# A change to a kernel

A Trainium2 kernel in Tile for eight cores. Each change is traced through the code before it is run; then its result is given, and at the end why.

## The inputs

From the reference program:

~~~python
D_MODEL = 2048
BATCH = 1
SEQ = 256
DEPTH = 1
CHUNK = 64
EPS = 1e-6
GLA_HEADS = 4
GLA_WIDTH = D_MODEL // 2
GLA_DV = GLA_WIDTH // GLA_HEADS
GLA_DK = GLA_DV // 2
GLA_QK = GLA_HEADS * GLA_DK
GLA_GATE_RANK = 16
GLA_TAU = 16.0
MLSTM_HEADS = 4
MLSTM_WIDTH = D_MODEL - GLA_WIDTH
MLSTM_DV = MLSTM_WIDTH // MLSTM_HEADS
MLSTM_DK = MLSTM_DV // 2
MLSTM_QK = MLSTM_HEADS * MLSTM_DK
CONV_WIDTH = 4
IN_SPLITS = (GLA_QK, GLA_QK, GLA_WIDTH, GLA_WIDTH, GLA_GATE_RANK,
             MLSTM_QK, MLSTM_QK, MLSTM_WIDTH, MLSTM_WIDTH, MLSTM_HEADS, MLSTM_HEADS)
IN_COLS = sum(IN_SPLITS)
PEER_HEADS = 8
N_KEYS = 128
N_EXPERTS = N_KEYS * N_KEYS
PEER_QDIM = 256
PEER_TOPK = 16
PEER_BLOCK = 128
PLE_DIM = 256
kernel_name = "hybrid_gla_mlstm_peer_ple"
_drawn_inputs = setup_float32
def setup_float32(seed: int = 0) -> dict:
    key = jax.random.key(0)
    ks = jax.random.split(key, 24)
    f32 = jnp.float32
    def nrm(k, shape, scale):
        return jax.random.normal(k, shape, f32) * scale
    def gain(k, shape):
        return 1.0 + 0.02 * jax.random.normal(k, shape, f32)
    return {
        "x": nrm(ks[0], (BATCH, SEQ, D_MODEL), 1.0),
        "p": nrm(ks[1], (DEPTH, BATCH, SEQ, PLE_DIM), 1.0),
        "norm_mix": gain(ks[2], (DEPTH, D_MODEL)),
        "w_in": nrm(ks[3], (DEPTH, D_MODEL, IN_COLS), D_MODEL ** -0.5),
        "gla_gate_up": nrm(ks[4], (DEPTH, GLA_GATE_RANK, GLA_QK), GLA_GATE_RANK ** -0.5),
        "gla_gate_bias": nrm(ks[5], (DEPTH, GLA_QK), 0.1),
        "gla_norm": gain(ks[6], (DEPTH, GLA_WIDTH)),
        "mlstm_conv_w": nrm(ks[7], (DEPTH, CONV_WIDTH, 2 * MLSTM_QK), CONV_WIDTH ** -0.5),
        "mlstm_conv_b": nrm(ks[8], (DEPTH, 2 * MLSTM_QK), 0.02),
        "mlstm_igate_bias": nrm(ks[9], (DEPTH, MLSTM_HEADS), 0.1),
        "mlstm_fgate_bias": 3.0 + 3.0 * jax.random.uniform(ks[10], (DEPTH, MLSTM_HEADS), f32),
        "mlstm_norm": gain(ks[11], (DEPTH, MLSTM_WIDTH)),
        "w_out": nrm(ks[12], (DEPTH, GLA_WIDTH + MLSTM_WIDTH, D_MODEL), (GLA_WIDTH + MLSTM_WIDTH) ** -0.5),
        "norm_ffn": gain(ks[13], (DEPTH, D_MODEL)),
        "peer_query": nrm(ks[14], (DEPTH, D_MODEL, PEER_HEADS * PEER_QDIM), D_MODEL ** -0.5),
        "peer_sub_keys": nrm(ks[15], (DEPTH, PEER_HEADS, 2, N_KEYS, PEER_QDIM // 2), (PEER_QDIM // 2) ** -0.5),
        "peer_u": nrm(ks[16], (DEPTH, N_EXPERTS, D_MODEL), D_MODEL ** -0.5),
        "peer_v": nrm(ks[17], (DEPTH, N_EXPERTS, D_MODEL), 0.5),
        "norm_ple": gain(ks[18], (DEPTH, D_MODEL)),
        "w_ple": nrm(ks[19], (DEPTH, PLE_DIM, D_MODEL), PLE_DIM ** -0.5),
        "w_ple_gate": nrm(ks[20], (DEPTH, D_MODEL, D_MODEL), D_MODEL ** -0.5),
        "norm_final": gain(ks[21], (D_MODEL,)),
    }
def setup_float32(seed=0):
    import zlib
    import numpy as np
    out = dict(_drawn_inputs(seed))
    spreads = {}
    factors = {'gla_norm': 24.06,
     'mlstm_conv_b': 3.103,
     'mlstm_igate_bias': 64.0,
     'mlstm_norm': 26.463,
     'norm_ple': 200.0,
     'norm_final': 21.194,
     'norm_ffn': 9.271}
    for name, (base, spread) in spreads.items():
        noise = np.random.default_rng([zlib.crc32(name.encode()), seed]).standard_normal(out[name].shape)
        drawn = base * np.exp(spread * noise) if base else spread * noise
        out[name] = __import__('jax').numpy.asarray(drawn.astype(out[name].dtype))
    for name, factor in factors.items():
        out[name] = (out[name] * factor).astype(out[name].dtype)
    return out
def setup_inputs():
    return {k: jnp.asarray(v).astype(jnp.bfloat16) for k, v in setup_float32(0).items()}
~~~

## The kernel

This version passes the check below. Parts that the changes do not touch are left out, as marked.

~~~python
from contextlib import ExitStack
import concourse.bass as bass
from concourse import mybir
from concourse.masks import make_identity
BF = mybir.dt.bfloat16
F32 = mybir.dt.float32
I32 = mybir.dt.int32
ACT = mybir.ActivationFunctionType
ALU = mybir.AluOpType
ALL = ("core_a", "core_b", "hbm")
GROUPS = [list(range(8))]
EPS = 1e-6
DUMP = None
def input_shard_spec():
    return {
        "w_out": (None, None, ALL),
        "norm_ffn": (None, ALL),
        "norm_ple": (None, ALL),
        "norm_final": (ALL,),
        "peer_query": (None, None, ALL),
        "peer_sub_keys": (None, ALL, None, None, None),
        "peer_u": (None, ALL, None),
# ... lines 23 to 26 left out
def kernel(tc, ins, outs):
# ... lines 28 to 32 left out
    def dump(name, ap, shape, dt):
        if DUMP is not None:
            d = nc.dram_tensor("dbg_" + name, shape, dt)
            nc.sync.dma_start(out=d.ap() if hasattr(d, "ap") and callable(d.ap) else d[:], in_=ap)
    with tc.manual_schedule(), tc.sbuf_pool(name="sb", bufs=1) as sb, tc.psum_pool(name="ps", bufs=1) as ps:
# ... lines 38 to 41 left out
        def mm(name="mm", cols=512):
            return ps.tile([128, cols], F32, name=name, tag="mm", bufs=4)
        def trp(n, parts=128):
            return ps.tile([128, n, 128], BF, name="trp", tag="tr", bufs=2)
        def rst_of(dst, ssum, scale):
            nc.scalar.activation(dst, ssum, ACT.Ln, scale=scale, bias=epsc[:dst.shape[0], :])
            nc.scalar.activation(dst, dst, ACT.Exp, scale=-0.5)
        nc.scalar.preload_act_table_set("natural_log_exp_and_others")
        vm = s1p.tile([16, 128], BF, name="vm")
        nc.scalar.dma_start(out=vm[:], in_=ins["norm_mix"][0].rearrange("(k p) -> k p", p=128))
        ident = sb.tile([128, 128], BF, name="ident")
        make_identity(nc, ident[:])
        ident_f = sb.tile([128, 128], F32, name="ident_f")
        nc.vector.tensor_copy(ident_f[:], ident[:])
        ones_bf = sb.tile([128, 128], BF, name="ones_bf")
        nc.vector.memset(ones_bf[:], 1.0)
        ones_f = sb.tile([128, 128], F32, name="ones_f")
        nc.vector.memset(ones_f[:], 1.0)
        epsc = sb.tile([128, 1], F32, name="epsc")
        nc.vector.memset(epsc[:], EPS)
        mhalf = sb.tile([128, 1], F32, name="mhalf")
        nc.vector.memset(mhalf[:], -0.5)
        x = ins["x"][0]
        xt = sx.tile([128, 2, 2048], BF, name="xt")
# ... lines 66 to 68 left out
        wq = s1p.tile([128, 16, 128], BF, name="wq")
        wk = s1p.tile([128, 16, 128], BF, name="wk")
        wv = s1p.tile([128, 16, 256], BF, name="wv")
        wg = s1p.tile([128, 16, 256], BF, name="wg")
        wl = s1p.tile([128, 16, 16], BF, name="wl")
# ... lines 74 to 81 left out
        vs = s1p.tile([10, 128], BF, name="vs")
        vn = s1p.tile([6, 128], BF, name="vn")
        brow = s1p.tile([128, 8], BF, name="brow")
        gup = s1p.tile([17, 128], BF, name="gup")
# ... lines 86 to 95 left out
        gnG = s1p.tile([128, 256], BF, name="gnG")
        gnM = s1p.tile([128, 256], BF, name="gnM")
        nc.sync.dma_start(out=gnG[:], in_=ins["gla_norm"][:, bass.ds(hd * 256, 256)].to_broadcast([128, 256]))
        nc.sync.dma_start(out=gnM[:], in_=ins["mlstm_norm"][:, bass.ds(hd * 256, 256)].to_broadcast([128, 256]))
        xs = s1p.tile([128, 2, 256], BF, name="xs")
        nc.sync.dma_start(out=xs[:], in_=x.rearrange("(a p) c -> p a c", p=128)[:, :, bass.ds(pid * 256, 256)])
        wo = sb.tile([128, 16, 256], BF, name="wo", tag="wo")
        nc.sync.dma_start(out=wo[:], in_=ins["w_out"][0].rearrange("(k p) c -> p k c", p=128))
        ptk = sb.tile([128, 2, 256], BF, name="ptk")
        nc.sync.dma_start(out=ptk[:], in_=ins["p"][0][0].rearrange("(a p) c -> p a c", p=128))
        sk = sb.tile([128, 2, 128], BF, name="sk")
        nc.sync.dma_start(out=sk[:], in_=ins["peer_sub_keys"][0][0].rearrange("a n d -> n a d"))
        wpl = sb.tile([128, 2, 256], BF, name="wpl")
        nc.sync.dma_start(out=wpl[:], in_=ins["w_ple"][0].rearrange("(k p) c -> p k c", p=128))
        NPE = 2
        ust = []
        def load_u(eng, e, lo=0, hi=2048):
            if len(ust) == e:
                ust.append(sb.tile([128, 2048], BF, name="ust", tag="ust", bufs=2))
            eng.dma_start(out=ust[e][:, lo:hi], in_=ins["peer_u"][0][e * 128:(e + 1) * 128, lo:hi])
        load_u(nc.sync, 0)
        wqy = sb.tile([128, 16, 256], BF, name="wqy")
        def load_wqy(eng, h):
            eng.dma_start(out=wqy[:, h * 8:h * 8 + 8, :], in_=ins["peer_query"][0].rearrange("(k p) c -> p k c", p=128)[:, h * 8:h * 8 + 8, :])
        load_wqy(nc.sync, 0)
        v0t = sb.tile([128, 16, 256], BF, name="v0t")
        pv = ins["peer_v"][0].rearrange("(e p) c -> p e c", p=128)
        tri = s1p.tile([128, 256], F32, name="tri")
        SC = 128.0 ** -0.5
# ... lines 125 to 127 left out
        mbig = s1p.tile([128, 256], F32, name="mbig")
# ... lines 129 to 131 left out
        io_i = sb.tile([128, 128], I32, name="io_i")
        nc.gpsimd.iota(io_i[:], [[1, 128]], base=0, channel_multiplier=0)
        io_b = sb.tile([128, 128], BF, name="io_b")
        code = sb.tile([128, 69], I32, name="code")
# ... lines 136 to 141 left out
        def warm(n, tag="sm"):
            w_ = mm("warm", 128) if tag == "mm" else ps.tile([128, 128], F32, name="warm", tag="sm", bufs=2)
            for _ in range(n):
                nc.tensor.matmul(w_[:, :], ident[:], ones_bf[:], start=True, stop=True)
        gTb = s1p.tile([32, 256], BF, name="gTb")
        nc.vector.memset(gTb[:], 1.0)
        warm(16)
        vmp = ps.tile([128, 16], BF, name="vmp", tag="sm", bufs=2)
        nc.tensor.transpose(vmp[:], vm[:], ident[:16, :16])
        vmt = sb.tile([128, 16], F32, name="vmt")
        nc.vector.tensor_copy(vmt[:], vmp[:])
        xnT = s1p.tile([128, 16, 256], BF, name="xnT")
        sst = sb.tile([128, 2], F32, name="sst")
        rst = sb.tile([128, 2], F32, name="rst")
        xsq = sx.tile([128, 2048], BF, name="xsq")
# ... lines 157 to 167 left out
        rX = s1p.tile([128, 256], F32, name="rX")
        gk_p = ps.tile([128, 2, 16], F32, name="gk_p", tag="sm", bufs=2)
        def gates_tok(tt):
            for k in range(16):
                nc.tensor.matmul(gk_p[:, tt, :], xnT[:, k, tt * 128:(tt + 1) * 128], wl[:, k, :], start=k == 0, stop=k == 15)
        qpad = s1p.tile([128, 260], BF, name="qpad")
        kpad = s1p.tile([128, 260], BF, name="kpad")
        nc.gpsimd.memset(qpad[:, 0:4], 0.0)
        nc.gpsimd.memset(kpad[:, 0:4], 0.0)
        vtp = ps.tile([128, 10], BF, name="vtp", tag="sm", bufs=2)
        nc.tensor.transpose(vtp[:], vs[:], ident[:10, :10])
        vh = s1p.tile([128, 10], F32, name="vh")
        q_p = mm("q_p", 256)
        def proj_h(p_, w, lo, hi):
            for k in range(lo, hi):
                nc.tensor.matmul(p_[:, :], w[:, k, :], xnT[:, k, :], start=k == 0, stop=k == 15)
        proj_h(q_p, wq, 0, 8)
        gates_tok(0)
        dgf = [sb.tile([128, 128], F32, name="dgf", tag="dgf", bufs=2) for _ in range(2)]
# ... lines 187 to 189 left out
        r_p = ps.tile([128, 256], F32, name="r_p", tag="sm", bufs=2)
# ... lines 191 to 193 left out
        gates_tok(1)
        proj_h(q_p, wq, 12, 16)
        gk = s1p.tile([128, 2, 16], F32, name="gk")
        nc.vector.tensor_copy(vh[:], vtp[:])
        dg = s1p.tile([128, 8, 128], BF, name="dg")
        for w in range(8):
            nc.gpsimd.tensor_scalar(dg[:, w, :], ident[:], vh[:, w:w + 1], None, ALU.mult)
        gsel = s1p.tile([128, 2, 2], F32, name="gsel")
        for c in range(2):
# ... lines 203 to 205 left out
        nc.vector.tensor_tensor(qpad[:, 4:260], q_p[:, :], rX[:], ALU.mult)
        k_p = mm("k_p", 256)
        proj_h(k_p, wk, 0, 3)
        v1 = s1p.tile([128, 2, 257], BF, name="v1")
        nc.gpsimd.memset(v1[:, :, 256:257], 1.0)
        sg = s1p.tile([128, 2, 256], F32, name="sg")
        pre = s1p.tile([128, 2, 256], F32, name="pre")
        def evac_k(k_p):
            nc.vector.tensor_tensor(kpad[:, 4:260], k_p[:, :], rX[:], ALU.mult)
        def proj_t(w, tt, name, p_=None, lo=0, hi=16):
            p_ = mm(name, 256) if p_ is None else p_
            for k in range(lo, hi):
                nc.tensor.matmul(p_[:, 0:256], xnT[:, k, tt * 128:(tt + 1) * 128], w[:, k, :], start=k == 0, stop=k == 15)
            return p_
        def evac_v(v_p, tt):
            nc.scalar.activation(v1[:, tt, 0:256], v_p[:, :], ACT.Copy, scale=rst[:, tt:tt + 1])
        def gate_pre(g_p, tt):
            nc.vector.tensor_scalar(pre[:, tt, :], g_p[:, :], rst[:, tt:tt + 1], -80.0, ALU.mult, ALU.max)
            sigm(sg[:, tt, :], pre[:, tt, :])
        def sigm(dst, src):
            nc.scalar.activation(dst, src, ACT.Exp, scale=-1.0)
            nc.scalar.activation(dst, dst, ACT.Ln, bias=1.0)
            nc.scalar.activation(dst, dst, ACT.Exp, scale=-1.0)
        y = s1p.tile([128, 2, 256], BF, name="y")
        yscr = s1p.tile([128, 256], F32, name="yscr")
        ssy = sb.tile([128, 2], F32, name="ssy")
        yT = s1p.tile([128, 2, 2, 128], BF, name="yT")
        def y_transpose(tt):
            t = ps.tile([128, 2, 128], BF, name="yt_p", tag="sm", bufs=2)
            for f in range(2):
                nc.tensor.transpose(t[:, f, :], y[:, tt, f * 128:(f + 1) * 128], ident[:])
            nc.vector.tensor_copy(yT[:, tt].rearrange("p f t -> p (f t)"), t[:].rearrange("p a t -> p (a t)"))
        h1 = sb.tile([128, 2, 2, 128], F32, name="h1")
        xg = s1p.tile([128, 2, 2, 128], F32, name="xg")
        vt = sb.tile([128, 6], F32, name="vt")
        def residual():
            t = ps.tile([128, 4, 128], BF, name="xt_p", tag="sm", bufs=2)
            for tt in range(2):
                for f in range(2):
                    nc.tensor.transpose(t[:, tt * 2 + f, :], xs[:, tt, f * 128:(f + 1) * 128], ident[:])
            vnp = ps.tile([128, 6], BF, name="vnp", tag="sm", bufs=2)
            nc.tensor.transpose(vnp[:], vn[:], ident[:6, :6])
            nc.scalar.copy(h1[:].rearrange("p a f t -> p (a f t)"), t[:].rearrange("p a t -> p (a t)"))
            nc.scalar.copy(vt[:], vnp[:])
        oy = s1p.tile([128, 2, 256], F32, name="oy")
        def residual_gain():
            nc.vector.tensor_tensor(xg[:], h1[:], vt[:, 0:2].unsqueeze(1).unsqueeze(3).to_broadcast([128, 2, 2, 128]), ALU.mult)
        UT = [sb.tile([128, 16, 256], BF, name="uta", tag="uta", bufs=4) for _ in range(NPE // 2)]
        def pe_transpose(e):
            for step in pe_transpose_steps(e):
                step()
        def pe_transpose_steps(e):
            ts = []
            def tr(h):
                ts.append(trp(8))
                for k in range(8):
                    d = h * 8 + k
                    nc.tensor.transpose(ts[h][:, k, :], ust[e][:, d * 128:(d + 1) * 128], ident[:])
            def ev(h):
                dst = UT[e // 2][:, h * 8:h * 8 + 8, (e % 2) * 128:(e % 2) * 128 + 128]
                if h == 0:
                    nc.vector.tensor_copy(dst, ts[h][:])
                else:
                    nc.scalar.copy(dst, ts[h][:])
            return [lambda: tr(0), lambda: tr(1), lambda: ev(0), lambda: ev(1)]
        def transposed(src, dst):
            t = trp(4)
            for tt in range(2):
                for f in range(2):
                    nc.tensor.transpose(t[:, tt * 2 + f, :], src[:, tt, f * 128:(f + 1) * 128], ident[:])
            nc.vector.tensor_copy(dst[:].rearrange("p a f t -> p (a f t)"), t[:].rearrange("p a t -> p (a t)"))
        p1x.close()
        with tc.If(ty < 1) as cmp:
            with tc.sbuf_pool(name="arm", bufs=1) as sa:
                gT_p = ps.tile([16, 256], F32, name="gT_p", tag="sm", bufs=2)
                for c in range(2):
                    nc.tensor.matmul(gT_p[:, c * 128:(c + 1) * 128], gk[:, c, :], dgf[c][:], start=True, stop=True)
                nc.scalar.copy(gTb[0:16, :], gT_p[:])
                proj_h(k_p, wk, 3, 7)
                z_p = mm("z_p", 256)
                nc.tensor.matmul(z_p[:, :], gup[:], gTb[0:17, :], start=True, stop=True)
                proj_h(k_p, wk, 7, 16)
                la = sa.tile([128, 256], F32, name="la")
                az = sa.tile([128, 256], F32, name="az")
# ... lines 290 to 293 left out
                b = sa.tile([128, 256], F32, name="b")
                nc.vector.tensor_tensor_scan(out=b[:], data0=la[:], data1=la[:], initial=0.0, op0=ALU.add, op1=ALU.bypass)
                b3 = b[:].rearrange("p (i l) -> p i l", l=32)
                eq = sa.tile([128, 8, 32], F32, name="eq")
# ... lines 298 to 300 left out
                dk = sa.tile([128, 1536], F32, name="dk")
                kd = sa.tile([128, 1536], BF, name="kd")
                kk = sa.tile([128, 1536], BF, name="kk")
# ... lines 304 to 312 left out
                evac_k(k_p)
                v_p = [proj_t(wv, tt, "v_p") for tt in range(2)]
                for tt in range(2):
                    evac_v(v_p[tt], tt)
                g0 = proj_t(wg, 0, "g_p", None, 0, 4)
                qd = sa.tile([128, 256], BF, name="qd")
                nc.vector.tensor_tensor(qd[:], eq[:].rearrange("p i l -> p (i l)"), qpad[:, 4:260], ALU.mult)
                nc.vector.tensor_tensor(kk[:, 0:512].rearrange("p (a n) -> p a n", a=4),
                                        kd[:, 0:512].rearrange("p (a n) -> p a n", a=4),
# ... lines 322 to 326 left out
                s0 = mm("s0", 256)
                s1 = mm("s1", 128)
                for i in range(8):
                    nc.tensor.matmul(s0[:, 32 * i:32 * i + 32], kk[:, offs[i]:offs[i] + 128], qd[:, 32 * i:32 * i + 32],
                                     start=True, stop=True)
                    if i >= 4:
                        nc.tensor.matmul(s1[:, 32 * (i - 4):32 * (i - 4) + 32], kk[:, offs[i] + 128:offs[i] + 256],
                                         qd[:, 32 * i:32 * i + 32], start=True, stop=True)
                p0 = sa.tile([128, 256], BF, name="p0")
                p1 = sa.tile([128, 128], BF, name="p1")
                nc.vector.tensor_tensor(p0[:], s0[:, :], tri[:], ALU.mult)
                nc.vector.tensor_tensor(p1[:], s1[:, :], tri[:, 0:128], ALU.mult)
                proj_t(wg, 0, "g_p", g0, 4, 12)
                op2 = mm("o_p", 512)
                op = [op2[:, 0:256], op2[:, 256:512]]
                nc.tensor.matmul(op[0], p0[:, 0:128], v1[:, 0, 0:256], start=True, stop=True)
                nc.tensor.matmul(op[1], p0[:, 128:256], v1[:, 0, 0:256], start=True, stop=False)
                nc.tensor.matmul(op[1], p1[:], v1[:, 1, 0:256], start=False, stop=True)
                proj_t(wg, 0, "g_p", g0, 12, 16)
                for tt in range(2):
                    nc.scalar.activation(yscr[:], op[tt], ACT.Square, accum_out=ssy[:, tt:tt + 1])
                rst_of(ssy[:], ssy[:], 1.0 / 256)
                gate_pre(g0, 0)
                g1 = proj_t(wg, 1, "g_p")
                def y_gain(tt):
                    nc.vector.scalar_tensor_tensor(out=oy[:, tt, :], in0=op[tt], scalar=ssy[:, tt:tt + 1],
                                                   in1=gnG[:], op0=ALU.mult, op1=ALU.mult)
                def y_silu(tt):
                    nc.vector.tensor_tensor(oy[:, tt, :], oy[:, tt, :], pre[:, tt, :], ALU.mult)
                def y_out(tt):
                    nc.vector.tensor_tensor(y[:, tt, :], oy[:, tt, :], sg[:, tt, :], ALU.mult)
# ... lines 358 to 369 left out
                y_transpose(1)
                st[2]()
                st[3]()
                warm(16)
        with cmp.Else():
            with tc.sbuf_pool(name="arm2", bufs=1) as sa:
                if_p = ps.tile([128, 512], F32, name="if_p", tag="tr", bufs=2)
# ... lines 377 to 380 left out
                proj_h(k_p, wk, 3, 16)
                lf = sa.tile([128, 256], F32, name="lf")
                af = sa.tile([128, 256], F32, name="af")
# ... lines 384 to 388 left out
                fc = sa.tile([128, 256], F32, name="fc")
                nc.vector.tensor_tensor_scan(out=fc[:], data0=lf[:], data1=lf[:], initial=0.0, op0=ALU.add, op1=ALU.bypass)
                c_p = ps.tile([128, 512], F32, name="c_p", tag="tr", bufs=2)
# ... lines 392 to 396 left out
                qkc = sa.tile([128, 512], F32, name="qkc")
# ... lines 398 to 400 left out
                ec = sa.tile([128, 512], F32, name="ec")
                sigm(ec[:], qkc[:])
                evac_v(v_p[0], 0)
                aa = sa.tile([128, 256], F32, name="aa")
                nc.vector.tensor_tensor(aa[:], if_p[:, 0:256], fc[:], ALU.subtract)
                cm = sa.tile([128, 256], F32, name="cm")
                nc.vector.tensor_tensor_scan(out=cm[:], data0=aa[:], data1=aa[:], initial=0.0, op0=ALU.max, op1=ALU.bypass)
                mrow = sa.tile([128, 256], F32, name="mrow")
                col = sa.tile([128, 4], F32, name="col")
                dscr = sa.tile([128, 2, 128], F32, name="dscr")
                wx = sa.tile([128, 384], F32, name="wx")
                nc.gpsimd.tensor_tensor(wx[:, 0:256], cm[:], mbig[:], ALU.add)
                nc.gpsimd.tensor_tensor(wx[:, 256:384], cm[:, 128:256], mbig[:, 0:128], ALU.add)
                def diag(n, src, tt):
                    nc.vector.tensor_tensor_reduce(out=dscr[:, tt, :], in0=src[:, tt * 128:(tt + 1) * 128], in1=ident[:], scale=1.0, scalar=0.0,
                                                   op0=ALU.mult, op1=ALU.add, accum_out=col[:, 2 * n + tt:2 * n + tt + 1])
# ... lines 417 to 419 left out
                qks = sa.tile([128, 512], BF, name="qks")
# ... lines 421 to 426 left out
                s0 = mm("s0", 256)
                s1 = mm("s1", 128)
                nc.tensor.matmul(s0[:, :], qks[:, 256:384], qks[:, 0:256], start=True, stop=True)
                nc.tensor.matmul(s1[:, :], qks[:, 384:512], qks[:, 128:256], start=True, stop=True)
                proj_t(wv, 1, "v_p", v_p[1], 12, 16)
                evac_v(v_p[1], 1)
                p0 = sa.tile([128, 256], BF, name="p0")
                p1 = sa.tile([128, 128], BF, name="p1")
                nc.vector.scalar_tensor_tensor(out=p0[:], in0=s0[:, :], scalar=SC, in1=wx[:, 0:256], op0=ALU.mult, op1=ALU.mult)
                nc.vector.scalar_tensor_tensor(out=p1[:], in0=s1[:, :], scalar=SC, in1=wx[:, 256:384], op0=ALU.mult, op1=ALU.mult)
                g = [ps.tile([128, 512], F32, name="g%d_p" % tt, tag="tr", bufs=2)[:, 0:256] for tt in range(2)]
                proj_t(wg, 0, "g_p", g[0], 0, 5)
                op = [mm("o_p%d" % tt, 257) for tt in range(2)]
                nc.tensor.matmul(op[0][:, :], p0[:, 0:128], v1[:, 0, :], start=True, stop=True)
# ... lines 441 to 444 left out
                dn = sa.tile([128, 2], F32, name="dn")
                dn2 = sa.tile([128, 2], F32, name="dn2")
# ... lines 447 to 460 left out
                def y_out(tt):
                    nc.vector.tensor_tensor(y[:, tt, :], oy[:, tt, :], sg[:, tt, :], ALU.mult)
# ... lines 463 to 475 left out
        HF = [128, 8, 256]
        yA = [sb.tile(HF, BF, name="yA%d" % tt) for tt in range(2)]
        hgA = sb.tile([128, 2, 8, 256], BF, name="hgA")
        sA1 = sb.tile([8, 2, 128], F32, name="sA1")
        pT = sb.tile([128, 2, 2, 128], BF, name="pT")
        ple = sb.tile([128, 2, 256], F32, name="ple")
        kT = sb.tile([128, 2, 128], BF, name="kT")
        def sender(cc):
            def bcast(i, dst, src, **kw):
                inc = cc.remote_dma_broadcast_einops(dst, src, remote_sem=cc.sems[i], **kw)
                cc.wait_inc(cc.sems[i], inc, acquire=[dst])
            return bcast
        def ssq_send(bcast, sqt, n, ssrc, i_s, dst_s):
            s_p = ps.tile([128, 128], F32, name="s_p", tag="sm", bufs=2)
            for f in range(2):
                nc.tensor.matmul(s_p[:, :n], ones_bf[:], sqt[:, f, :n], start=f == 0, stop=f == 1)
            nc.scalar.copy(ssrc, s_p[0:1, :n])
            bcast(i_s, dst_s, ssrc, repeat="R p f -> S (R p) f")
        def gain_send(bcast, acc, gcol, base, hg, i_h, dst_h):
            for f in range(2):
                nc.vector.scalar_tensor_tensor(out=hg[:, f], in0=acc[:, f], scalar=vt[:, gcol + f:gcol + f + 1], in1=base[:, f],
                                               op0=ALU.mult, op1=ALU.add)
            bcast(i_h, dst_h, hg.rearrange("p f t -> p (f t)"), repeat="R p f -> S p R f")
        def squares(h, n):
            sqt = sb.tile([128, 2, 128], BF, name="sqt", tag="sqt", bufs=3)
            nc.scalar.activation(sqt[:, :, :n], h, ACT.Square)
            return sqt
        with tc.collective(replica_groups=GROUPS, shared_outs=[yA[0][:], yA[1][:], hgA[:], sA1[:]], sems=6) as cc:
# ... lines 504 to 510 left out
            hg = s1p.tile([128, 2, 2, 128], BF, name="hg")
            ss1 = sb.tile([1, 2, 128], F32, name="ss1")
# ... lines 513 to 527 left out
            warm(12)
            wgt = sb.tile([128, 16, 256], BF, name="wo", tag="wo")
            pg = ins["w_ple_gate"][0].rearrange("(k p) c -> p k c", p=128)
            qqs = []
            def query(tt, mid=None):
                qq = mm("qq", 256)
                for a in range(2):
                    if a and mid:
                        mid()
                    for k in range(16):
                        nc.tensor.matmul(qq[:, a * 128:(a + 1) * 128], wqy[:, k, a * 128:(a + 1) * 128],
                                         hgA[:, tt, k // 2, (k % 2) * 128:(k % 2) * 128 + 128], start=k == 0, stop=k == 15)
                qqs.append(qq)
            query(0, lambda: ssq_send(bcast, sq[1], 128, ss1[:, 1, :], 5, sA1[:, 1, :]))
            pe_transpose(1)
# ... lines 543 to 545 left out
        def dma_transposes(lo, hi):
            for e in range(lo, hi, 2):
                if e < 8:
                    UT.append(sb.tile([128, 16, 256], BF, name="uta", tag="uta", bufs=4))
                else:
                    UT.append(s2.tile([128, 16, 256], BF, name="utb", tag="utb", bufs=4))
                nc.sync.dma_start_transpose(out=UT[e // 2][:], in_=ins["peer_u"][0][e * 128:(e + 2) * 128, :])
        dma_transposes(NPE, 10)
        nc.sync.dma_start(out=v0t[:, 0:8, :], in_=pv[:, 0:8, 0:256])
        def hgk(k):
            return hgA[:, :, k // 2, (k % 2) * 128:(k % 2) * 128 + 128]
        rB = s2.tile([128, 256], F32, name="rB")
        qhi = s2.tile([128, 2, 2, 128], BF, name="qhi")
        qlo = s2.tile([128, 2, 2, 128], BF, name="qlo")
        qf = s2.tile([128, 2, 2, 128], F32, name="qf")
        Ga = s2.tile([128, 16, 256], BF, name="Ga")
        L = s2.tile([128, 2, 48], BF, name="L")
        LT = s2.tile([16, 3, 256], BF, name="LT")
        query(1)
        t = trp(2)
        for a in range(2):
            nc.tensor.transpose(t[:, a, :], sk[:, a, :], ident[:])
        nc.vector.tensor_copy(kT[:].rearrange("p a n -> p (a n)"), t[:].rearrange("p a n -> p (a n)"))
        nc.vector.tensor_copy(io_b[:], io_i[:])
        rb_p = ps.tile([128, 256], F32, name="rb_p", tag="sm", bufs=2)
        nc.tensor.matmul(rb_p[:, :], ones_f[0:8, :], sA1[:].rearrange("r a t -> r (a t)"), start=True, stop=True)
        rst_of(rB[:], rb_p[:, :], 1.0 / 2048)
        for tt in range(2):
            rb2 = rB[:, tt * 128:(tt + 1) * 128].unsqueeze(1).to_broadcast([128, 2, 128])
            nc.vector.tensor_tensor(qf[:, tt], qqs[tt][:, :].rearrange("p (a t) -> p a t", a=2), rb2, ALU.mult)
            nc.scalar.copy(qhi[:, tt], qf[:, tt])
        for tt in range(2):
            nc.vector.tensor_tensor(qlo[:, tt], qf[:, tt], qhi[:, tt], ALU.subtract)
        def scores(tt):
            sc_p = ps.tile([128, 256], F32, name="sc_p", tag="sm", bufs=2)
            for a in range(2):
                for n, qx in enumerate((qhi, qlo)):
                    nc.tensor.matmul(sc_p[:, a * 128:(a + 1) * 128], qx[:, tt, a, :], kT[:, a, :], start=n == 0, stop=n == 1)
            return sc_p
        def routing(tt, sc_p):
            sp = s2.tile([128, 2, 128], F32, name="sp", tag="sp", bufs=2)
            tv = s2.tile([128, 2, 16], F32, name="tv", tag="tv", bufs=2)
            for a in range(2):
                yield nc.vector.scalar_tensor_tensor(
                    out=sp[:, a, :].bitcast(I32), in0=sc_p[:, a * 128:(a + 1) * 128].bitcast(I32), scalar=-128,
                    in1=io_i[:], op0=ALU.bitwise_and, op1=ALU.bitwise_or)
            for a in range(2):
                yield nc.vector.max(tv[:, a, 0:8], sp[:, a, :])
            for a in range(2):
                yield nc.vector.match_replace(sp[:, a, :], tv[:, a, 0:8], sp[:, a, :], -3e38)
            for a in range(2):
                yield nc.vector.max(tv[:, a, 8:16], sp[:, a, :])
            cand = s2.tile([128, 69], F32, name="cand", tag="cand", bufs=2)
            for (o, a0, na, nb) in ((0, 0, 2, 16), (32, 2, 3, 5), (47, 5, 11, 2)):
                yield nc.vector.tensor_tensor(cand[:, o:o + na * nb].rearrange("p (a b) -> p a b", a=na),
                                              tv[:, 0, a0:a0 + na].unsqueeze(2).to_broadcast([128, na, nb]),
                                              tv[:, 1, 0:nb].unsqueeze(1).to_broadcast([128, na, nb]), ALU.add)
            yield nc.vector.scalar_tensor_tensor(out=cand[:].bitcast(I32), in0=cand[:].bitcast(I32), scalar=-256,
                                                 in1=code[:], op0=ALU.bitwise_and, op1=ALU.bitwise_or)
            ki = s2.tile([128, 2, 16], I32, name="ki", tag="ki", bufs=2)
            top = s2.tile([128, 16], F32, name="top", tag="top", bufs=2)
            yield nc.vector.max(top[:, 0:8], cand[:])
            yield nc.vector.match_replace(cand[:], top[:, 0:8], cand[:], -3e38)
            yield nc.vector.max(top[:, 8:16], cand[:])
            nm = s2.tile([128, 1], F32, name="nm", tag="nm", bufs=2)
            yield nc.vector.tensor_scalar(nm[:], top[:, 0:1], -1.0, None, ALU.mult)
            ex = s2.tile([128, 16], F32, name="ex", tag="ex", bufs=2)
            zs = s2.tile([128, 1], F32, name="zs", tag="zs", bufs=2)
            nc.scalar.activation(ex[:], top[:], ACT.Exp, bias=nm[:], accum_out=zs[:])
            yield nc.vector.tensor_scalar(ki[:], tv[:].bitcast(I32), 127, None, ALU.bitwise_and)
            ab = s2.tile([128, 2, 16], I32, name="ab", tag="ab", bufs=2)
            yield nc.vector.tensor_scalar(ab[:, 0, :], top[:].bitcast(I32), 4, 15, ALU.logical_shift_right, ALU.bitwise_and)
            yield nc.vector.tensor_scalar(ab[:, 1, :], top[:].bitcast(I32), 15, None, ALU.bitwise_and)
            oh = s2.tile([128, 2, 16, 16], F32, name="oh", tag="oh", bufs=2)
            for a in range(2):
                yield nc.vector.tensor_tensor(oh[:, a], ab[:, a, :].unsqueeze(2).to_broadcast([128, 16, 16]),
                                              io_i[:, 0:16].unsqueeze(1).to_broadcast([128, 16, 16]), ALU.is_equal)
            if tt:
                kf = s2.tile([128, 2, 16], F32, name="kf")
                nc.vector.tensor_copy(kf[:], ki[:])
                yield None
                yield nc.gpsimd.tensor_tensor(oh[:], oh[:], kf[:].unsqueeze(2).to_broadcast([128, 2, 16, 16]), ALU.mult)
            else:
                for a in range(2):
                    yield nc.vector.tensor_tensor(oh[:, a], oh[:, a], ki[:, a, :].unsqueeze(1).to_broadcast([128, 16, 16]), ALU.mult)
            with nc.allow_low_precision("small integers"):
                nc.vector.tensor_reduce(L[:, tt, 0:32], oh[:].rearrange("p a s r -> p (a s) r"), axis=mybir.AxisListType.X, op=ALU.add)
            yield nc.vector.reciprocal(zs[:], zs[:])
            yield nc.vector.tensor_scalar(L[:, tt, 32:48], ex[:], zs[:], None, ALU.mult)
        def l_transpose(tt):
            lt_p = ps.tile([16, 3, 128], BF, name="lt_p", tag="sm", bufs=2)
            for v in range(3):
                nc.tensor.transpose(lt_p[:, v, :], L[:, tt, v * 16:(v + 1) * 16], ident[:])
            nc.vector.tensor_copy(LT[:, :, tt * 128:(tt + 1) * 128], lt_p[:])
        a_ps = {}
        def act_mm(e):
            a_ps[e] = mm("a_p", 256)
            for k in range(16):
                nc.tensor.matmul(a_ps[e][:, :].rearrange("p (a t) -> p a t", a=2), UT[e // 2][:, k, (e % 2) * 128:(e % 2) * 128 + 128],
                                 hgk(k), start=k == 0, stop=k == 15)
        def act_evac(e):
            nc.vector.tensor_tensor(Ga[:, e, :], a_ps[e][:, :], rB[:], ALU.mult)
        def act_gelu(e):
            nc.scalar.activation(Ga[:, e, :], Ga[:, e, :], ACT.Gelu_apprx_tanh)
        act_mm(0)
        pair = [routing(tt, scores(tt)) for tt in range(2)]
        def route(n):
            for _ in range(n):
                for r in pair:
                    next(r, None)
        act_evac(0)
        route(6)
        act_mm(1)
        act_evac(1)
        route(4)
        act_mm(2)
        route(6)
        act_mm(3)
        act_evac(2)
        route(20)
        act_mm(4)
        act_mm(5)
        for tt in range(2):
            l_transpose(tt)
        act_evac(3)
        act_evac(4)
        vv, vld = [v0t], []
        def load_v(eng, c, h, after=9):
            if len(vv) == c:
                if c < 5:
                    vv.append(sb.tile([128, 16, 256], BF, name="uta", tag="uta", bufs=4))
                else:
                    vv.append(s2.tile([128, 16, 256], BF, name="utb", tag="utb", bufs=4))
            ld = eng.dma_start(out=vv[c][:, h * 8:h * 8 + 8, :], in_=pv[:, h * 8:h * 8 + 8, c * 256:(c + 1) * 256])
            if len(vld) >= after and after < 9:
                tc.add_manual_dep(ld.ins, vld[-after].ins.name, mybir.DependencyInfo(mybir.DependencyClass.Sync, mybir.DependencyReason.DATA),
                                  reason="keeps the DMA queue short for the exchanges")
            vld.append(ld)
        transposed(ptk, pT)
        act_mm(6)
        lsA = sb.tile([128, 3, 32], BF, name="lsA")
# ... lines 687 to 692 left out
        for tt in range(2):
            pl_p = ps.tile([128, 2, 128], F32, name="pl_p", tag="sm", bufs=2)
# ... lines 695 to 702 left out
        WD = s2.tile([128, 128, 32], BF, name="WD", tag="big8", bufs=1)
        def onehots(g4):
            ohA = s2.tile([128, 4, 128], BF, name="ohA", tag="ohA", bufs=3)
            ohB = s2.tile([128, 4, 128], BF, name="ohB", tag="ohB", bufs=3)
            sl = slice(g4 * 4, g4 * 4 + 4)
            nc.vector.tensor_tensor(ohA[:], lsA[:, 0, sl].unsqueeze(2).to_broadcast([128, 4, 128]),
                                    io_b[:].unsqueeze(1).to_broadcast([128, 4, 128]), ALU.is_equal)
            for q in range(4):
                eng = nc.gpsimd if g4 % 2 and q < 3 else nc.vector
                t = g4 * 4 + q
                eng.tensor_scalar(ohB[:, q, :], io_b[:], lsA[:, 1, t:t + 1], lsA[:, 2, t:t + 1], ALU.is_equal, ALU.mult)
            return ohA, ohB
        def dense_w(g4, oh):
            w_p = ps.tile([128, 512], F32, name="w_p", tag="tr", bufs=2)
            for q in range(4):
                nc.tensor.matmul(w_p[:, q * 128:(q + 1) * 128], oh[1][:, q, :], oh[0][:, q, :], start=True, stop=True)
            nc.scalar.copy(WD[:, :, g4 * 4:g4 * 4 + 4].rearrange("p i q -> p q i"), w_p[:, :].rearrange("p (q i) -> p q i", q=4))
# ... lines 720 to 732 left out
        hpA = [sb.tile([128, 8, 256], BF, name="ust", tag="ust", bufs=2) for _ in range(2)]
        WA = sb.tile([128, 8, 512], BF, name="WA")
        sA2 = sb.tile([8, 256], F32, name="sA2")
        sA3 = sb.tile([8, 256], F32, name="sA3")
        with tc.collective(replica_groups=GROUPS, sems=16,
# ... lines 738 to 747 left out
            for h in range(2):
                nc.sync.dma_start(out=wgt[:, h * 8:h * 8 + 8, :], in_=pg[:, h * 8:h * 8 + 8, :])
            def weigh(tt, lo, hi):
                ge = Ga[:, lo:hi, tt * 128:(tt + 1) * 128].rearrange("p e (r t) -> p e r t", r=4)
                we = WA[:, tt * 4:tt * 4 + 4, lo * 32:hi * 32].rearrange("p r (e t) -> p e r t", e=hi - lo)
                nc.vector.tensor_tensor(ge, ge, we, ALU.mult)
# ... lines 754 to 766 left out
            TG = [(0, 128), (128, 80), (208, 48)]
            LAST = 2
            def part_of(buf, off, n):
                return buf[:].rearrange("p r f -> p (r f)")[:, off:off + 16 * n].rearrange("p (r f) -> p r f", r=8)
# ... lines 771 to 775 left out
            part = [s2.tile([128, 8, 2, n], BF, name="part%d" % g) for g, (t0, n) in enumerate(TG)]
            hp = [s2.tile([128, 2, n], BF, name="hp%d" % g) for g, (t0, n) in enumerate(TG)]
            ss2 = sb.tile([1, 256], F32, name="ss2")
            ss3 = sb.tile([1, 256], F32, name="ss3")
            h1v = [h1[:, 0], h1[:, 1, :, 0:80], h1[:, 1, :, 80:128]]
            dgv = s2.tile([128, 2, 128], BF, name="dgv")
            for f in range(2):
                nc.gpsimd.tensor_scalar(dgv[:, f], ident[:], vt[:, 4 + f:5 + f], None, ALU.mult)
            h1g = s2.tile([128, 2, 208], F32, name="h1g")
            for g in range(2):
                t0, n = TG[g]
                for f in range(2):
                    nc.gpsimd.tensor_scalar(h1g[:, f, t0:t0 + n], h1v[g][:, f], vt[:, 2 + f:3 + f], None, ALU.mult)
            def v_chunks(g, lo, hi):
                t0, n = TG[g]
                for c in range(lo, hi):
                    f_p = ps.tile([128, 2, n], F32, name="f_p", tag="mm", bufs=4)
                    for f in range(2):
                        for e in range(16):
                            nc.tensor.matmul(f_p[:, f, :], vv[c][:, e, f * 128:(f + 1) * 128], Ga[:, e, t0:t0 + n],
                                             start=e == 0, stop=e == 15)
                    if c % 2:
                        nc.vector.tensor_copy(part[g][:, c], f_p[:])
                    else:
                        nc.scalar.copy(part[g][:, c], f_p[:])
                if hi == 8:
                    bcast(1 + g, fA[g], part[g][:].rearrange("p c f t -> p c (f t)"), rearrange="R p S f -> S p R f")
            h2p, sqs, col, rB2, gt, h3g = {}, {}, {}, {}, {}, {}
            rp, rps = {}, {}
            def reduce_h1(g):
# ... lines 806 to 808 left out
                else:
                    r_p = ps.tile([128, 2, n], F32, name="rs_p", tag="sm", bufs=2)
# ... lines 811 to 817 left out
            def reduce(g):
# ... lines 819 to 821 left out
                sqs[g] = sb.tile([128, 2, 128], BF, name="sqt", tag="sqt", bufs=3)
                h2p[g] = s2.tile([128, 2, n], F32, name="h2p_%d" % g)
# ... lines 824 to 836 left out
            def reduce_tail(g):
                t0, n = TG[g]
                if g == LAST:
                    for f in range(2):
                        nc.vector.tensor_tensor(h2p[g][:, f], rp[g][f][:], ple[:, f, t0:t0 + n], ALU.add)
                else:
                    nc.vector.tensor_tensor(h2p[g][:], rps[g], h1v[g], ALU.add)
                    nc.scalar.activation(sqs[g][:, :, :n], h2p[g][:], ACT.Square)
                    nc.vector.tensor_tensor(h2p[g][:], h2p[g][:], ple[:, :, t0:t0 + n], ALU.add)
            def send_ssq2(g):
                t0, n = TG[g]
                ssq_send(bcast, sqs[g], n, ss2[:, t0:t0 + n], 7 + g, sA2[:, t0:t0 + n])
            def column(src, g, name):
                t0, n = TG[g]
                c_p = ps.tile([n, 1], F32, name=name, tag="sm", bufs=2)
                nc.tensor.matmul(c_p[:, :], src[:, t0:t0 + n], ones_f[0:8, 0:1], start=True, stop=True)
                cl = s2.tile([n, 1], F32, name="col", tag="col", bufs=6)
                nc.vector.tensor_scalar(cl[:], c_p[:], 1.0 / 2048, EPS, ALU.mult, ALU.add)
                nc.gpsimd.tensor_tensor(cl[:], cl[:], mhalf[0:n, :], ALU.pow)
                return cl
            def gate_mm(g, lo, hi):
                t0, n = TG[g]
                if lo == 0:
                    gt[g] = ps.tile([128, 2, n], F32, name="gt_p", tag="tr", bufs=2)
                for i in range(lo, hi):
                    f, k = i // 16, i % 16
                    nc.tensor.matmul(gt[g][:, f, :], wgt[:, k, f * 128:(f + 1) * 128],
                                     hA[g][:, k // 2, (k % 2) * n:(k % 2) * n + n], start=k == 0, stop=k == 15)
            def gate_col(g):
                col[g] = column(sA2, g, "c2_p")
            diag = {}
            def gate_diag(g):
                t0, n = TG[g]
                diag[g] = sb.tile([n, n], F32, name="dgf2", tag="dgf2", bufs=2)
                nc.vector.tensor_scalar(diag[g][:], ident[0:n, 0:n], col[g][:, 0:1], None, ALU.mult)
            def gate_row(g):
                t0, n = TG[g]
                rB2[g] = ps.tile([128, n], F32, name="r2_p", tag="sm", bufs=2)
                nc.tensor.matmul(rB2[g][:, :], ones_f[0:n, :], diag[g][:], start=True, stop=True)
            def gate_apply(g):
                t0, n = TG[g]
                h3 = h3g[g] = s2.tile([128, 2, n], BF, name="h3_%d" % g)
                sqs[g] = sb.tile([128, 2, 128], BF, name="sqt", tag="sqt", bufs=3)
                gs = [s2.tile([128, n], F32, name="gs", tag="gs", bufs=4) for _ in range(2)]
                rBs = s2.tile([128, n], F32, name="rBs", tag="rBs", bufs=2)
# ... lines 882 to 890 left out
            def final_send(g):
                t0, n = TG[g]
                t = ps.tile([n, 2, 128], F32, name="o_p", tag="tr", bufs=2)
                for f in range(2):
                    nc.tensor.matmul(t[:, f, :], h3g[g][:, f, :], dgv[:, f, :], start=True, stop=True)
                osl = s2.tile([n, 256], BF, name="osl", tag="osl", bufs=2)
                nc.vector.tensor_copy(osl[:], t[:].rearrange("p a c -> p (a c)"))
                bcast(10 + g, oA[g], osl[:], repeat="R p f -> S p R f")
                ssq_send(bcast, sqs[g], n, ss3[:, t0:t0 + n], 13 + g, sA3[:, t0:t0 + n])
            rc = {}
            def final_rstd(g):
                t0, n = TG[g]
                if g < LAST:
                    rc[g] = column(sA3, g, "c3_p")
                else:
                    c_p = ps.tile([n, 1], F32, name="c4_p", tag="sm", bufs=2)
                    nc.tensor.matmul(c_p[:, :], sA3[:, t0:t0 + n], ones_f[0:8, 0:1], start=True, stop=True)
                    rc[g] = s2.tile([n, 1], F32, name="col", tag="col", bufs=6)
                    rst_of(rc[g][:], c_p[:], 1.0 / 2048)
            def store(g):
                t0, n = TG[g]
                of = s2.tile([n, 8, 256], BF, name="of", tag="of", bufs=2)
                o_v = out[0, t0:t0 + n, :].rearrange("t (r c) -> t r c", r=8)
                if g == LAST:
                    nc.vector.tensor_scalar(of[:, 0:6], oA[g][:, 0:6, :], rc[g][:], None, ALU.mult)
                    nc.scalar.activation(of[:, 6:8], oA[g][:, 6:8, :], ACT.Copy, scale=rc[g][:])
                else:
                    nc.vector.tensor_scalar(of[:], oA[g], rc[g][:], None, ALU.mult)
                nc.sync.dma_start(out=o_v, in_=of[:])
# ... lines 920 to 971 left out
~~~

## The check

Each version is built for the chip and then run in the instruction-level simulator with its race detector on. The run must end, and the outputs must be finite and agree with the reference within bounds. A version can fail by a data race, a semaphore race, a deadlock, NaN or inf, wrong values, a read of memory that it has not written, or a refusal by the build. The simulator fills memory that was never written with NaN and refuses most reads of bytes that still belong to an earlier tile. Tile gives a tile its slot at its first write; tiles of one tag take their slots in the order in which the code first writes them, while other ready work may be reordered; a deadlock over slots is found when the kernel is built.

## Change 1, to the kernel above

~~~diff
--- before.py
+++ after.py
@@ -203,13 +203,14 @@
             nc.vector.scalar_tensor_tensor(out=gsel[:, c, :], in0=gk_p[:, c, bass.ds(hd + 8, 2, 4)], scalar=rst[:, c:c + 1],
                                            in1=brow[:, bass.ds(hd, 2, 4)], op0=ALU.mult, op1=ALU.add)
         nc.vector.tensor_copy(gk[:], gk_p[:])
-        nc.vector.tensor_tensor(qpad[:, 4:260], q_p[:, :], rX[:], ALU.mult)
         k_p = mm("k_p", 256)
         proj_h(k_p, wk, 0, 3)
         v1 = s1p.tile([128, 2, 257], BF, name="v1")
         nc.gpsimd.memset(v1[:, :, 256:257], 1.0)
         sg = s1p.tile([128, 2, 256], F32, name="sg")
         pre = s1p.tile([128, 2, 256], F32, name="pre")
+        def evac_q():
+            nc.vector.tensor_tensor(qpad[:, 4:260], q_p[:, :], rX[:], ALU.mult)
         def evac_k(k_p):
             nc.vector.tensor_tensor(kpad[:, 4:260], k_p[:, :], rX[:], ALU.mult)
         def proj_t(w, tt, name, p_=None, lo=0, hi=16):
@@ -281,6 +282,7 @@
                 for c in range(2):
                     nc.tensor.matmul(gT_p[:, c * 128:(c + 1) * 128], gk[:, c, :], dgf[c][:], start=True, stop=True)
                 nc.scalar.copy(gTb[0:16, :], gT_p[:])
+                evac_q()
                 proj_h(k_p, wk, 3, 7)
                 z_p = mm("z_p", 256)
                 nc.tensor.matmul(z_p[:, :], gup[:], gTb[0:17, :], start=True, stop=True)
@@ -378,6 +380,7 @@
                     for c in range(2):
                         o_ = if_p[:, j * 256 + c * 128:j * 256 + c * 128 + 128]
                         nc.tensor.matmul(o_, gsel[:, c, j:j + 1].to_broadcast([128, 128]), ident_f[:], start=True, stop=True)
+                evac_q()
                 proj_h(k_p, wk, 3, 16)
                 lf = sa.tile([128, 256], F32, name="lf")
                 af = sa.tile([128, 256], F32, name="af")
@@ -525,7 +528,14 @@
                     load_u(nc.gpsimd, 1, 1024, 2048)
                 nc.vector.tensor_tensor(h1[:, tt], h1[:, tt], m2, ALU.add)
                 sq[tt] = squares(h1[:, tt], 128)
-            warm(12)
+            st = pe_transpose_steps(1)
+            st[0]()
+            t = ps.tile([128, 2, 128], BF, name="kt_p", tag="sm", bufs=2)
+            for a in range(2):
+                nc.tensor.transpose(t[:, a, :], sk[:, a, :], ident[:])
+            nc.vector.tensor_copy(kT[:].rearrange("p a n -> p (a n)"), t[:].rearrange("p a n -> p (a n)"))
+            st[2]()
+            warm(6)
             wgt = sb.tile([128, 16, 256], BF, name="wo", tag="wo")
             pg = ins["w_ple_gate"][0].rearrange("(k p) c -> p k c", p=128)
             qqs = []
@@ -539,7 +549,8 @@
                                          hgA[:, tt, k // 2, (k % 2) * 128:(k % 2) * 128 + 128], start=k == 0, stop=k == 15)
                 qqs.append(qq)
             query(0, lambda: ssq_send(bcast, sq[1], 128, ss1[:, 1, :], 5, sA1[:, 1, :]))
-            pe_transpose(1)
+            st[1]()
+            st[3]()
         ph1.close()
         ph2 = ExitStack()
         s2 = ph2.enter_context(tc.sbuf_pool(name="s2", bufs=1, reuse_waits="tile"))
@@ -562,10 +573,6 @@
         L = s2.tile([128, 2, 48], BF, name="L")
         LT = s2.tile([16, 3, 256], BF, name="LT")
         query(1)
-        t = trp(2)
-        for a in range(2):
-            nc.tensor.transpose(t[:, a, :], sk[:, a, :], ident[:])
-        nc.vector.tensor_copy(kT[:].rearrange("p a n -> p (a n)"), t[:].rearrange("p a n -> p (a n)"))
         nc.vector.tensor_copy(io_b[:], io_i[:])
         rb_p = ps.tile([128, 256], F32, name="rb_p", tag="sm", bufs=2)
         nc.tensor.matmul(rb_p[:, :], ones_f[0:8, :], sA1[:].rearrange("r a t -> r (a t)"), start=True, stop=True)
@@ -638,9 +645,10 @@
                 nc.tensor.transpose(lt_p[:, v, :], L[:, tt, v * 16:(v + 1) * 16], ident[:])
             nc.vector.tensor_copy(LT[:, :, tt * 128:(tt + 1) * 128], lt_p[:])
         a_ps = {}
-        def act_mm(e):
-            a_ps[e] = mm("a_p", 256)
-            for k in range(16):
+        def act_mm(e, lo=0, hi=16):
+            if lo == 0:
+                a_ps[e] = mm("a_p", 256)
+            for k in range(lo, hi):
                 nc.tensor.matmul(a_ps[e][:, :].rearrange("p (a t) -> p a t", a=2), UT[e // 2][:, k, (e % 2) * 128:(e % 2) * 128 + 128],
                                  hgk(k), start=k == 0, stop=k == 15)
         def act_evac(e):
@@ -648,6 +656,7 @@
         def act_gelu(e):
             nc.scalar.activation(Ga[:, e, :], Ga[:, e, :], ACT.Gelu_apprx_tanh)
         act_mm(0)
+        act_mm(1, 0, 4)
         pair = [routing(tt, scores(tt)) for tt in range(2)]
         def route(n):
             for _ in range(n):
@@ -655,7 +664,7 @@
                     next(r, None)
         act_evac(0)
         route(6)
-        act_mm(1)
+        act_mm(1, 4, 16)
         act_evac(1)
         route(4)
         act_mm(2)
@@ -789,6 +798,16 @@
             def v_chunks(g, lo, hi):
                 t0, n = TG[g]
                 for c in range(lo, hi):
+                    if (g, c) == (0, 0):
+                        f_ps = [mm("f_p", n) for _ in range(2)]
+                        for e0, e1 in ((0, 14), (14, 16)):
+                            for f in range(2):
+                                for e in range(e0, e1):
+                                    nc.tensor.matmul(f_ps[f][:, :], vv[c][:, e, f * 128:(f + 1) * 128], Ga[:, e, t0:t0 + n],
+                                                     start=e == 0, stop=e == 15)
+                        nc.vector.tensor_copy(part[g][:, c, 0], f_ps[0][:, :])
+                        nc.scalar.copy(part[g][:, c, 1], f_ps[1][:, :])
+                        continue
                     f_p = ps.tile([128, 2, n], F32, name="f_p", tag="mm", bufs=4)
                     for f in range(2):
                         for e in range(16):
~~~

### Trace

1. The diff, hunk by hunk.
 - The multiply of `q_p` by `rX` into `qpad[:, 4:260]` leaves straight-line code and becomes `evac_q()` (PSUM tag "mm", VectorE).
 - `evac_q()` is called in the `tc.If` arm after the `gTb` copy.
 - `evac_q()` is called in the Else arm after the `if_p` matmuls.
 - In the first collective, `warm(12)` becomes `st[0]()`, a new tile `kt_p` (tag "sm"), the copy into `kT`, `st[2]()` and `warm(6)`.
 - `pe_transpose(1)` becomes `st[1]()`, `st[3]()` after `query(0, ...)`.
 - The old `sk` transposes into `trp(2)` (tag "tr") and the old `kT` copy go.
 - `act_mm` takes `lo, hi`; expert 1 is split into k 0..3 before the scores and 4..15 after `route(6)`.
 - `v_chunks` for (0, 0) uses two "mm" tiles and an e order of 0..13, then 14..15.

2. `evac_q`: does any read of `qpad` come before the write? The printed readers are in the arms: `qd` in the first arm reads `qpad[:, 4:260]`, far below the call. The Else arm's convolution is in left-out lines. It feeds `qkc`, which is declared after `proj_h(k_p, wk, 3, 16)`, and the call stands before that. Columns 0..3 still come from the GpSimd memset. Exactly one arm runs, and each calls `evac_q` once.

3. Are the operands still alive in the arms? `p1x.close()` comes between. `rX` is an `s1p` tile, and `evac_k` reads `rX` in the arms of the passing code, as `proj_t` reads `xnT` from the same pool. `q_p` is closed over by name and no printed line rebinds it. The instruction has one PSUM input and one SBUF input, which VectorE allows, and writes bf16 to SBUF.

4. Can holding `q_p` longer lock the four "mm" slots? Number them from `q_p`: `q_p` 0, `k_p` 1. In the first arm `z_p` takes 2, `v_p[0]` 3, `v_p[1]` 0, `g0` 1. The first write of `v_p[1]` waits for `evac_q`. On VectorE, `evac_q` precedes everything in the arm that depends on those tiles, and it waits only for `proj_h(q_p, wq, 12, 16)` and `rX`, both before the If. TensorE reaches `v_p[1]` only later, so every wait points backwards in program order. A hidden "mm" tile before the arm would shift the numbers without turning a wait forward, unless three stood between `q_p` and the call; the printed neighbours show only `k_p`.

5. Does a tile first written outside the If and read in both arms release correctly? `k_p` is such a tile already: its first matmuls are outside, its reads are in the arms, and `g0` reuses its slot inside the first arm. `q_p` now has the same pattern. In the Else arm `if_p` is in "tr", so the `evac_q` placed after those matmuls adds no slot demand. The omitted Else "mm" tiles follow the call.

6. Transposes of `ust[1]`: `st[0]()` runs `tr(0)`, appending `ts[0]`, a [128, 8, 128] bf16 tile of 2048 bytes, one bank. It transposes d = 0..7, columns 0..1023. Is that half loaded by then? The context shows `load_u(nc.gpsimd, 1, 1024, 2048)` in the preceding loop, so `ust[1]` exists. The earlier half's load is unseen. Between the loop and the old `pe_transpose(1)` every line is printed, and none loads `ust`, so both loads precede `st[0]()` too.

7. Step order: `st[0]` appends `ts[0]`; `st[2]` is `ev(0)`, which reads `ts[0]` on VectorE. `st[1]` appends `ts[1]`, d = 8..15; `st[3]` is `ev(1)`, which reads `ts[1]` on ScalarE. The list indices agree. Destinations are `UT[0][:, 0:8, 128:256]` and `UT[0][:, 8:16, 128:256]`, the same 16 rows as before. `act_mm(1)` reads them later.

8. `kT`: it is declared in `sb` before the collective, and `sk` is loaded by the sync DMA near the start. `kt_p` holds two 128-column bf16 transposes, 512 bytes per partition; unit step and even runs land properly, as the Trainium skill's PSUM page states for 2-byte transposes. The "sm" order becomes `kt_p`, warm, then `s_p` inside `mid`. `s_p` may reuse `kt_p`'s slot, whose VectorE reader is issued before `warm(6)`. Warm has no reader, and TensorE completes it. The rebinding of `t` and `st` reaches no printed later use before a fresh assignment. `scores` reads `kT` after the collective.

9. Could the earlier wait for `ust[1]` on TensorE make a cross-core deadlock? `query(0)` waits for `hgA` from all cores. Those sends, on each core, belong to the omitted lines before this block. The `ust[1]` load is a local DMA issued before `st[0]`. The tt = 1 square sum still goes out in `mid`, and `sA1` is read only after the collective. No send needed by `query(0)` was moved behind a receive.

10. Split `act_mm(1)`: k = 0 sets start and the first call ends at k = 3; then `scores` writes "sm" banks; k = 4..15 follow with stop at 15. "mm" order is qq, qq, a0, a1. Does anything clear a1's bits while it is open? `scores` starts groups in other banks, and `act_mm(2)`, the next "mm" tile, is written after k = 15. `act_evac(1)` follows the second part. `lo == 0` allocates once, and all single-argument calls keep 0..16.

11. `v_chunks(0, 0, ...)`: n = 128. `f_ps[0]` and `f_ps[1]` are separate "mm" tiles, hence separate banks. The trips are f = 0 with e 0..13, f = 1 with e 0..13, then e 14..15 for each. Two groups are open at once: would the second start erase the first? The skill says a first matmul clears bits over its own 2 KiB bank; the banks differ, so neither loses its partial sum. Start falls at e = 0 and stop at e = 15, once per group.

12. The copies write `part[0][:, 0, 0]` and `part[0][:, 0, 1]`, each [128, 128], from two banks on two engines. Together they fill the [2, n] block of c = 0. `continue` skips only that trip's old body; the `hi == 8` broadcast is outside the loop. Two tiles fit four slots, and the copies are in program order before c = 1. Ga 14..15 are read by the same call as before, so earlier writers remain earlier.

13. Weighing: no printed read loses its writer, and no slot wait points forward. The riskiest new access is the arm-local read of `q_p`, closed by its match with `k_p` and by `evac_q` standing ahead of any arm tile that reuses the slot. The second is the interleaved pair in `v_chunks`, closed by two tiles. The left-out Else lines leave a small residue. The forecast is a pass.

Verdict before the run: it passes the check (chance of passing: 88 in 100).

### Result

The version deadlocked.

~~~text
concourse.bass_interp.DeadlockException: Deadlock detected!
Tile s1_495 (needed by I-501, InstMatmult from kernel.py::335) is waiting for a slot of tag 'mm' of pool 'ps' (bufs=4); all of that tag's slots are held by g_p_484, k_p_369, q_p_297, s0_494.
If the tiles on a line above must be live at the same time, raise bufs= for their tag or give some of them another tag.
Core 0, ins I-502, InstMatmult from kernel.py::332 deadlocked waiting for instruction I-501, InstMatmult from kernel.py::335 to start in instruction I-502
Core 0, ins I-503, InstMatmult from kernel.py::335 deadlocked waiting for instruction I-502, InstMatmult from kernel.py::332 to start in instruction I-503
Core 0, ins I-503, InstMatmult from kernel.py::335 deadlocked waiting for instruction I-501, InstMatmult from kernel.py::335 to start in instruction I-503
Core 0, ins I-504, InstMatmult from kernel.py::332 deadlocked waiting for instruction I-503, InstMatmult from kernel.py::335 to start in instruction I-504
Core 0, ins I-504, InstMatmult from kernel.py::332 deadlocked waiting for instruction I-502, InstMatmult from kernel.py::332 to start in instruction I-504
Core 0, ins I-505, InstMatmult from kernel.py::335 deadlocked waiting for instruction I-503, InstMatmult from kernel.py::335 to start in instruction I-505
Core 0, ins I-505, InstMatmult from kernel.py::335 deadlocked waiting for instruction I-504, InstMatmult from kernel.py::332 to start in instruction I-505
Core 0, ins I-506, InstMatmult from kernel.py::332 deadlocked waiting for instruction I-504, InstMatmult from kernel.py::332 to start in instruction I-506
Core 0, ins I-506, InstMatmult from kernel.py::332 deadlocked waiting for instruction I-505, InstMatmult from kernels/tile_own_8
~~~

## Trying a fix

On core 0, `s1_495` finds the four "mm" slots held by `g_p_484`, `k_p_369`, `q_p_297` and `s0_494`; the message is cut at its end. `q_p` and `k_p` are written before `tc.If` and read in both arms. Both reads precede `g0` in the first arm, yet both slots stay held, so such tiles are released only after the join. `k_p` alone left three slots for `g0`, `s0` and `s1`; `g0` stays open until its k 12..15. The in-arm `evac_q()` calls leave two. The Else arm has the same slip: `v_p[1]` is open while `s0` and `s1` are written. One repair is to end `q_p`'s use before the If. Moving its tag would not serve: `if_p` and `c_p` need both "tr" slots, and PSUM's eight banks are taken.

~~~diff
--- before.py
+++ after.py
@@ -276,4 +276,5 @@
                     nc.tensor.transpose(t[:, tt * 2 + f, :], src[:, tt, f * 128:(f + 1) * 128], ident[:])
             nc.vector.tensor_copy(dst[:].rearrange("p a f t -> p (a f t)"), t[:].rearrange("p a t -> p (a t)"))
+        evac_q()
         p1x.close()
         with tc.If(ty < 1) as cmp:
@@ -283,5 +284,4 @@
                     nc.tensor.matmul(gT_p[:, c * 128:(c + 1) * 128], gk[:, c, :], dgf[c][:], start=True, stop=True)
                 nc.scalar.copy(gTb[0:16, :], gT_p[:])
-                evac_q()
                 proj_h(k_p, wk, 3, 7)
                 z_p = mm("z_p", 256)
@@ -381,5 +381,4 @@
                         o_ = if_p[:, j * 256 + c * 128:j * 256 + c * 128 + 128]
                         nc.tensor.matmul(o_, gsel[:, c, j:j + 1].to_broadcast([128, 128]), ident_f[:], start=True, stop=True)
-                evac_q()
                 proj_h(k_p, wk, 3, 16)
                 lf = sa.tile([128, 256], F32, name="lf")
~~~

The last read of `q_p` now stands before the If, after the first three `k_p` steps, so each arm again has three "mm" slots, as in the passing kernel. `qpad` is still written before either arm reads it. The remaining risk is a fault that the deadlock hid: the earlier reads of `ust[1]` and `sk`, the split group of `act_mm(1)`, or the two open groups in `v_chunks`. Their printed order and slot counts look sound. Chance of passing: 88 in 100.

The patched version passed the check.

The run confirms that the patch cures the deadlock; the patched version was not run on a chip. It gives up the multiply's place inside the arms. "released only after the join" and the Else arm's "same slip" are unproven: the message shows only the first arm. That `k_p` is "read in both arms" and that "`if_p` and `c_p` need both" slots rests on left-out lines. Sharing one 384-column tile between `s0` and `s1` would be another repair, untested here.

## Why change 1 failed

The deciding rule comes from Tile and agrees with the message: a tile's release depends on all its accessors. An accessor in the Else therefore keeps the slot held through the first arm, however early that arm's own read stands. Before the change the multiply stood ahead of the If and freed `q_p` there, so the first arm's peak was exactly four tiles.

On a chip. The build stops while the instructions are being ordered, so no program exists and nothing reaches a chip.

The trace in hindsight. Step 4 went to the right place and closed it wrongly. It numbered slots in rotation ("`v_p[1]` 0, `g0` 1") and assumed that the first arm's own read frees `q_p` and `k_p`. It also stopped at `g0`, never counting `s0` and `s1`, the two tiles that decide.

Step 5 repeats the error: "`g0` reuses its slot inside the first arm" is false, since the message lists both tiles as held together. It took `k_p` as a harmless precedent, when `k_p` already cost one of four slots and left none spare. Its claim that the Else call "adds no slot demand" is false too: that call is an accessor of `q_p` beyond the first arm. Step 13 builds its pass on these two steps.

The printed code sufficed: `evac_q()` appears in both arms, and `s0` and `s1` are written in one loop while `g0` is unfinished. Listing live tiles at `s1` gives five against `bufs=4`. The patched version takes `q_p` off that list. Step 12's "Two tiles fit four slots" concerns a different place and is not touched by this message.

To carry over. When a pooled tile first written before a Tile `If` is read or written in the Else, count that tile as holding its slot through the whole first arm. Then list every live tile of its tag at the arm's fullest point against `bufs`.
